# A change to a kernel

A Trainium2 kernel in raw Bass. Each change is traced through the code before it is run; then its result is given, and at the end why.

## The inputs

From the reference program:

~~~python
D_MODEL = 1024
BATCH = 1
SEQ = 256
DEPTH = 2
A_WIDTH = D_MODEL // 2
A_GROUPS = 4
A_GROUP_CH = A_WIDTH // A_GROUPS
A_CHUNK = 128
B_HEAD_DIM = 64
B_HEADS = (D_MODEL // 2) // B_HEAD_DIM
B_WIDTH = B_HEADS * B_HEAD_DIM
MOBA_BLOCK = 256
MOBA_TOPK = 3
MOBA_Q_CHUNK = 8
C_HEAD_DIM = 64
C_HEADS = D_MODEL // C_HEAD_DIM
C_WIDTH = C_HEADS * C_HEAD_DIM
DILATED_CONFIGS = ((128, 1), (512, 4), (2048, 16))
DIL_BLOCK = 128
EVEN_IN = 3 * A_WIDTH + 4 * B_WIDTH
EVEN_MIX = A_WIDTH + B_WIDTH
ODD_IN = 4 * C_WIDTH
N_EVEN = (DEPTH + 1) // 2
N_ODD = DEPTH // 2
NORM_EPS = 1e-6
kernel_name = "hybrid_gmlp_moba_dilated_trunk"
_drawn_inputs = setup_inputs
def setup_inputs(seed: int = 0) -> dict:
    key = jax.random.key(seed)
    ks = jax.random.split(key, 11)
    f32 = jnp.float32
    nrm = jax.random.normal
    return {
        "x": nrm(ks[0], (BATCH, SEQ, D_MODEL), f32),
        "norm_g": 1.0 + 0.05 * nrm(ks[1], (DEPTH, D_MODEL), f32),
        "final_norm_g": 1.0 + 0.05 * nrm(ks[2], (D_MODEL,), f32),
        "ab_w_in": nrm(ks[3], (N_EVEN, D_MODEL, EVEN_IN), f32) * D_MODEL ** -0.5,
        "ab_w_out": nrm(ks[4], (N_EVEN, EVEN_MIX, D_MODEL), f32) * EVEN_MIX ** -0.5,
        "gmlp_ln_g": 1.0 + 0.05 * nrm(ks[5], (N_EVEN, A_WIDTH), f32),
        "gmlp_ln_b": 0.02 * nrm(ks[6], (N_EVEN, A_WIDTH), f32),
        "gmlp_w_s": nrm(ks[7], (N_EVEN, A_GROUPS, A_CHUNK, A_CHUNK), f32) * A_CHUNK ** -0.5,
        "gmlp_b_s": 1.0 + 0.1 * nrm(ks[8], (N_EVEN, A_GROUPS, A_CHUNK), f32),
        "c_w_in": nrm(ks[9], (N_ODD, D_MODEL, ODD_IN), f32) * D_MODEL ** -0.5,
        "c_w_out": nrm(ks[10], (N_ODD, C_WIDTH, D_MODEL), f32) * C_WIDTH ** -0.5,
    }
def setup_inputs(seed=0):
    import zlib
    import numpy as np
    out = dict(_drawn_inputs(seed))
    spreads = {}
    factors = {'gmlp_ln_g': 6.24, 'gmlp_ln_b': 23.588, 'gmlp_b_s': 3.219}
    for name, (base, spread) in spreads.items():
        noise = np.random.default_rng([zlib.crc32(name.encode()), seed]).standard_normal(out[name].shape)
        drawn = base * np.exp(spread * noise) if base else spread * noise
        out[name] = __import__('jax').numpy.asarray(drawn.astype(out[name].dtype))
    for name, factor in factors.items():
        out[name] = (out[name] * factor).astype(out[name].dtype)
    return out
~~~

## The kernel

This version passes the check below. Parts that the changes do not touch are left out, as marked.

~~~python
import math
from contextlib import ExitStack
import concourse.bass as bass
from concourse import mybir
from concourse.alu_op_type import AluOpType as ALU
P = 128
SEQ = 256
TILES = SEQ // P
D = 1024
CHUNKS = D // P
BLOCK = 512
HALF_CHUNKS = CHUNKS // 2
HEAD = 64
EVEN_HEADS = 8
ODD_HEADS = 16
HEADS_OF_SET = 8
GROUPS = 4
EPS = 1e-6
SCALE = HEAD ** -0.5
MASKED = -1e30
GELU_C = math.sqrt(2.0 / math.pi)
GELU_A = 0.044715
RAW_SLOTS = 3
SPLIT_SLOTS = 9
SOON, AHEAD, RATE, MOST_TURNS, LAG = 4, 13, 2.0, 5.0, 2
HEADS_AT = (
# ... lines 27 to 36 left out
EVEN_AT = (
# ... lines 38 to 42 left out
NORM_AT = (
    (-13, ("residual", 0, 0)), (-10, ("residual", 0, 1)), (-6, ("scale", 0)), (-3, ("hidden", 0)),
    (-2, ("residual", 1, 0)), (4, ("residual", 1, 1)), (5, ("scale", 1)), (12, ("hidden", 1)),
)
ODD_AT = (
    (1, ("gating", 2)), (4, ("y_pair", 4)), (7, ("y_pair", 5)), (19, ("gating", 3)), (21, ("y_pair", 6)),
    (22, ("y_pair", 7)),
)
END_AT = (
    (12, ("residual", 2, 0)), (11, ("residual", 2, 1)), (7, ("scale", 2)), (9, ("residual", 3, 0)),
)
ROWS_AT, WINDOWS_AT = (3, -1)
KEYS_AGAIN_AT = (5, 6, 5)
KEYS_AGAIN_BY = ("act", "dve")
WARM = 12
def plan():
    halves, groups, items = [], [], []
    def whole(matrix, column, kind, place):
        g = len(groups)
        groups.append((kind, place))
        for part in range(2):
            h = len(halves)
            halves.append((matrix, part * HALF_CHUNKS, column))
            items.extend((g, h, q, None) for q in range(2))
    def output(matrix, parts):
        g = len(groups)
        groups.extend([("residual", 0), ("residual", 1)])
        for part in parts:
            h = len(halves)
            halves.extend((matrix, part * HALF_CHUNKS, c * BLOCK) for c in range(2))
            for tile in range(TILES):
                items.extend((g + tile, h + c, q, c) for c in range(2) for q in range(2))
    u, v, ga, q, k, vv, gb = (i * BLOCK for i in range(7))
    whole("even_in", vv, "value", 0)
    whole("even_in", q, "query", 0)
    whole("even_in", k, "key", 0)
    whole("even_in", v, "gelu", 1)
    whole("even_in", gb, "gate", 1)
    whole("even_in", u, "gelu", 0)
    whole("even_in", ga, "gate", 0)
    output("even_out", (1, 0))
    g, h = len(groups), len(halves)
    groups.extend([("value_tile", 0), ("value_tile", 1)])
    halves.extend(("odd_in", part * HALF_CHUNKS, 2 * D + c * BLOCK) for c in range(2) for part in range(2))
    for tile in range(TILES):
        items.extend((g + tile, h + i, q, i // 2) for i in range(4) for q in range(2))
    for c in range(2):
        whole("odd_in", c * BLOCK, "query", c)
        whole("odd_in", D + c * BLOCK, "key", c)
    for c in range(2):
        whole("odd_in", 3 * D + c * BLOCK, "gate", c)
    output("odd_out", (0, 1))
    return halves, groups, items
HALVES, GROUPS_OF_BANKS, ITEMS = plan()
FIRST_ODD = GROUPS_OF_BANKS.index(("value_tile", 0))
LAST_ITEM_OF_GROUP = {item[0]: n for n, item in enumerate(ITEMS)}
LAST_ITEM_OF_QUARTER = {2 * item[1] + item[2]: n for n, item in enumerate(ITEMS)}
VALUE_KINDS = ("value", "value_tile")
SPLIT_KINDS = ("query", "key")
def steps():
    out = []
    for quarter in range(4):
        if quarter:
            out += [("turned_x", 2 * quarter), ("turned_x", 2 * quarter + 1), ("round", quarter), ("rest", quarter)]
        else:
            out += [("turned_x", 0), ("first_round", 0), ("first_rest", 0), ("turned_x", 1), ("first_round", 1),
                    ("first_rest", 1)]
    split = 4
    first_item = {}
    for n, item in enumerate(ITEMS):
        first_item.setdefault(item[0], n)
    extra = {}
    def at(position, *what):
        extra.setdefault(position, []).extend(what)
    def heads(heads_set, start):
        for stage, places in zip(("values", "transpose", "scores"), HEADS_AT[heads_set]):
            for n, place in enumerate(places):
                at(start + place, (stage, heads_set * len(places) + n))
    at(2 * first_item[1] + ROWS_AT, ("rows", 0))
    at(2 * first_item[1] + WINDOWS_AT, ("windows", 0))
    even = 2 * first_item[3]
    heads(0, even)
    for place, step in EVEN_AT:
        at(even + place, step)
    odd = 2 * first_item[9]
    for place, step in NORM_AT:
        at(odd + place, step)
    for last_keys, place in zip((2, 12, 14), KEYS_AGAIN_AT):
        at(2 * first_item[last_keys + 1] + place, ("again", last_keys, 1))
    heads(1, 2 * first_item[13])
    heads(2, 2 * first_item[15])
    for place, step in ODD_AT:
        at(2 * first_item[16] + place, step)
    end = 2 * len(ITEMS)
    for place, step in END_AT:
        at(end - place, step)
    first_use = {}
    for n, item in enumerate(ITEMS):
        first_use.setdefault(2 * item[1] + item[2], n)
    freed, turns, rounded = {}, 0.0, []
    for n, item in enumerate(ITEMS):
        if n >= 2:
            turns = min(turns + (RATE if item[3] is None else RATE / 2), MOST_TURNS)
        for half in range(2):
            while half == 0 and n >= 2 and split < 2 * len(HALVES):
                soon = first_use[split] <= n + SOON
                before = split - SPLIT_SLOTS
                if before >= 0 and freed.get(before, n) > n - 1:
                    break
                if not soon and (turns < 1.0 or first_use[split] > n + AHEAD):
                    break
                if split == 6:
                    out.append(("squares", 0))
                out.append(("round", split))
                rounded.append(split)
                split += 1
                turns = max(turns - 1.0, -1.0)
            while rounded and (len(rounded) > LAG or first_use[rounded[0]] <= n + 1):
                out.append(("rest", rounded.pop(0)))
            out.extend(extra.pop(2 * n + half, ()))
            out.append(("product", n, half))
        if LAST_ITEM_OF_QUARTER[2 * item[1] + item[2]] == n:
            freed[2 * item[1] + item[2]] = n
        g = item[0]
        if LAST_ITEM_OF_GROUP[g] == n and GROUPS_OF_BANKS[g][0] not in ("gelu", "residual"):
            out.append(("evacuate", g))
            if GROUPS_OF_BANKS[g][0] == "value":
                out.append(("rows_copy", 0))
            if GROUPS_OF_BANKS[g][0] == "key":
                out.append(("again", g, 0))
    assert not extra, extra
    out.extend([("residual", 3, 1), ("scale", 3)])
    return out
def count_of_kind(kinds, group):
    return sum(k in kinds for k, _ in GROUPS_OF_BANKS[: group + 1])
def build(nc, x, x_turned, final_norm_g, ab_w_in, ab_w_out, gmlp_ln_g, gmlp_ln_b, gmlp_w_s, gmlp_b_s,
          c_w_in, c_w_out, out):
    fp32 = mybir.dt.float32
    fp32r = mybir.dt.float32r
    int32 = mybir.dt.int32
    ACT = mybir.ActivationFunctionType
    matrices = {"even_in": ab_w_in[0], "even_out": ab_w_out[0], "odd_in": c_w_in[0], "odd_out": c_w_out[0]}
# ... lines 185 to 187 left out
    N_HEADS = EVEN_HEADS + ODD_HEADS
    ctx = ExitStack()
    with ctx:
        def sb(name, shape, dtype=fp32):
            return ctx.enter_context(nc.sbuf_tensor(name, shape, dtype))
        def sem(name):
            return ctx.enter_context(nc.semaphore(name))
# ... lines 195 to 240 left out
        k_twice = (yT_lo, yT_lo, k_own)
# ... lines 242 to 249 left out
        banks = [ctx.enter_context(nc.psum_tensor(f"products{i}", [P, BLOCK], fp32)) for i in range(4)]
        score_banks = [ctx.enter_context(nc.psum_tensor(f"scores{i}", [P, BLOCK], fp32)) for i in range(2)]
        turn_bank = ctx.enter_context(nc.psum_tensor("turned", [P, BLOCK], fp32))
        value_bank = ctx.enter_context(nc.psum_tensor("attended", [P, BLOCK], fp32))
# ... lines 254 to 270 left out
        heads_high, heads_low = sem("heads_high"), sem("heads_low")
        low_cleared = sem("low_cleared")
        keys_twice = [sem(f"keys_twice{i}") for i in range(2)]
        const_pool = sem("const_pool")
        iota_ready, mask_count = sem("iota_ready"), sem("mask_count")
        mask_built = sem("mask_built")
# ... lines 277 to 292 left out
        def pair(group):
            return banks[2 * (group % 2)], banks[2 * (group % 2) + 1]
        def wait_emptied(engine, group):
            if GROUPS_OF_BANKS[group][0] in VALUE_KINDS:
                engine.wait_ge(act_emptied, count_of_kind(VALUE_KINDS, group))
            elif GROUPS_OF_BANKS[group][0] in SPLIT_KINDS:
                engine.wait_ge(heads_low, 2 * count_of_kind(SPLIT_KINDS, group))
            elif GROUPS_OF_BANKS[group][0] == "residual":
                engine.wait_ge(added, 2 * count_of_kind(("residual",), group))
            else:
                engine.wait_ge(dve_emptied, count_of_kind(("gate", "gelu"), group))
        def dve_emptied_before(group):
            return count_of_kind(("gate", "gelu"), group - 1)
        def tanh_writes_before(group):
            return TILES * dve_emptied_before(group)
        def value_column(head):
            return HEAD * (head if head < EVEN_HEADS else head - EVEN_HEADS)
        def rows_of(side):
            return slice(side * HEAD, (side + 1) * HEAD)
        def split_source(group):
            return (tanh[:, 0, :], tanh[:, 1, :]) if set_of_heads(group) == 0 else pair(group)
        def set_of_heads(group):
            return count_of_kind(SPLIT_KINDS, group - 1) // 2
        def heads_of(bank, side):
            return slice(4 * bank + side, 4 * bank + side + 3, 2)
        def y_place(n):
            first = (4, 6, 0, 2)[n] if n < HALF_CHUNKS else 2 * (n - HALF_CHUNKS)
            return first, (turn_bank if n in (1, 3, 7) else value_bank)
        def keys_again(engine, copy, group, i):
            heads_set = set_of_heads(group)
            to = k_twice[heads_set]
            engine.wait_ge(heads_high, 2 * count_of_kind(SPLIT_KINDS, group - 1) + i + 1)
            for side in range(2):
                last = copy(to[rows_of(1 - side), heads_of(i, side), :],
                            to[rows_of(side), heads_of(i, side), :].bitcast(fp32))
            last.then_inc(keys_twice[i], 1)
        block = ctx.enter_context(nc.Block())
        @block.sync
        def _(sp):
            for n, (matrix, chunk, column) in enumerate(HALVES):
                if n >= RAW_SLOTS:
                    sp.wait_ge(lo_ready, 2 * (n - RAW_SLOTS + 1))
                rows = matrices[matrix][chunk * P:(chunk + HALF_CHUNKS) * P, column:column + BLOCK]
                rows = rows.rearrange("(k p) c -> p k c", p=P)
                if n == 0:
                    sp.dma_start(w_raw[:, 0, 0], rows[:, 0]).then_inc(w_first[0], 16)
                    sp.dma_start(w_raw[:, 0, 1], rows[:, 1]).then_inc(w_first[1], 16)
                    sp.dma_start(w_raw[:, 0, 2:4], rows[:, 2:4]).then_inc(w_loaded[0], 16)
                    sp.dma_start(xT[:, 6:8], rest_of_x[:, 6:8]).then_inc(xT_loaded[4], 16)
                    continue
                if n == 1:
                    sp.dma_start(w_raw[:, 1, 0:2], rows[:, 0:2]).then_inc(w_first[2], 16)
                    sp.dma_start(w_raw[:, 1, 2:4], rows[:, 2:4]).then_inc(w_loaded[1], 16)
                    continue
                sp.dma_start(w_raw[:, n % RAW_SLOTS], rows).then_inc(w_loaded[n % RAW_SLOTS], 16)
                if n == 2:
                    for t in range(TILES):
                        sp.dma_start(h[:, t, :], x_tiles[t]).then_inc(x_loaded[t], 16)
                if n == 3:
                    sp.dma_start(wsT, gmlp_w_s[0]).then_inc(ws_loaded, 16)
                    sp.dma_start(ln_g, gmlp_ln_g.partition_broadcast(P)).then_inc(ln_loaded, 16)
                    sp.dma_start(ln_b, gmlp_ln_b.partition_broadcast(P)).then_inc(ln_loaded, 16)
                    sp.dma_start(bias_s[:], gmlp_b_s[0]).then_inc(bias_loaded, 16)
            for t in range(TILES):
                sp.wait_ge(scaled, 2 * TILES + t + 1)
                sp.dma_start(out_tiles[t][:, 0:BLOCK], hn[:, t, 0:BLOCK]).then_inc(stored, 16)
                sp.wait_ge(final_act, t + 1)
                sp.dma_start(out_tiles[t][:, BLOCK:D], hn[:, t, BLOCK:D]).then_inc(stored, 16)
            sp.wait_ge(stored, 16 * 2 * TILES)
        @block.gpsimd
        def _(pool):
            nc.gpsimd.memset(ones[:], 1.0).then_inc(ones_ready, 1)
            nc.gpsimd.memset(power[:], -0.5)
            nc.gpsimd.memset(ident[:], 0.0)
            nc.gpsimd.memset(mask_even[:], 0.0).then_inc(const_pool, 1)
            pool.wait_ge(const_pool, 1)
            nc.gpsimd.affine_select(out=ident[:], in_=ident[:], compare_op=ALU.not_equal, fill=1.0,
                                    base=0, pattern=[[-1, P]], channel_multiplier=1)
            nc.gpsimd.affine_select(out=mask_even[:, P:], in_=mask_even[:, P:], compare_op=ALU.is_ge,
                                    fill=MASKED, base=0, pattern=[[-1, P]],
                                    channel_multiplier=1).then_inc(const_pool, 1)
            nc.gpsimd.iota(rel_i, pattern=[[-1, 2 * P]], base=P + SEQ, channel_multiplier=1)
            nc.gpsimd.memset(in_window, 1.0).then_inc(iota_ready, 1)
            pool.wait_ge(iota_ready, 1)
            nc.gpsimd.affine_select(out=in_window, in_=in_window, compare_op=ALU.is_ge, fill=0.0, base=0,
                                    pattern=[[1, 2 * P]], channel_multiplier=-1).then_inc(iota_ready, 1)
            def root_of_squares(n):
                first, second = sumsq[:, n, 0:1], sumsq[:, n, 1:2]
                nth = n - TILES
                pool.wait_ge(squares, 2 * nth + 1)
                nc.gpsimd.tensor_scalar(first, first, EPS, None, ALU.add).then_inc(with_eps, 1)
                pool.wait_ge(squares, 2 * nth + 2)
                pool.wait_ge(with_eps, 2 * nth + 1)
                nc.gpsimd.tensor_tensor(first, first, second, ALU.add).then_inc(with_eps, 1)
                pool.wait_ge(with_eps, 2 * nth + 2)
                nc.gpsimd.tensor_tensor(rstd[:, n:n + 1], first, power[:], ALU.pow).then_inc(rstd_ready, 1)
            def first_root():
                pool.wait_ge(first_squares, TILES)
                nc.gpsimd.tensor_scalar(mean_square[:], mean_square[:], EPS, None, ALU.add).then_inc(rstd_parts, 1)
                pool.wait_ge(rstd_parts, 1)
                nc.gpsimd.tensor_tensor(rstd[:, 0:TILES], mean_square[:], power[:].to_broadcast([P, TILES]),
                                        ALU.pow).then_inc(rstd_parts, 1)
                pool.wait_ge(rstd_parts, 2)
                nc.gpsimd.tensor_scalar(half_rstd[:], rstd[:, 0:TILES], 0.5, None, ALU.mult).then_inc(rstd_parts, 1)
                nc.gpsimd.tensor_scalar(gelu_rstd[:], rstd[:, 0:TILES], math.sqrt(GELU_C * GELU_A), None, ALU.mult)
                nc.gpsimd.tensor_scalar(ln_eps[:], mean_square[:], 4 * EPS, None, ALU.mult)
                pool.wait_ge(rstd_parts, 3)
                nc.gpsimd.tensor_tensor(quarter_rstd2[:], half_rstd[:], half_rstd[:], ALU.mult).then_inc(rstd_parts, 1)
            pool.wait_ge(xT_loaded[0], 16)
            nc.gpsimd.tensor_copy(gain_of[:], first_gain).then_inc(gains_kept, 1)
            first_root()
            nc.gpsimd.memset(k_low[:].bitcast(fp32), 0.0).then_inc(low_cleared, 1)
            pool.wait_ge(ws_loaded, 16)
            nc.gpsimd.affine_select(out=wsT, in_=wsT, compare_op=ALU.is_ge, fill=0.0, base=0,
                                    pattern=[[0, GROUPS], [1, P]], channel_multiplier=-1).then_inc(ws_masked, 1)
            pool.wait_ge(mask_built, 1)
            nc.gpsimd.affine_select(out=mask_odd[:], in_=mask_odd[:], compare_op=ALU.is_ge, fill=MASKED,
                                    base=P, pattern=[[-1, 2 * P]], channel_multiplier=1).then_inc(mask_built, 1)
            for t in range(TILES):
                pool.wait_ge(stats2, t + 1)
                nc.gpsimd.tensor_tensor(meanvar[:, t, 1:2], meanvar[:, t, 1:2], ln_eps[:, t:t + 1],
                                        ALU.add).then_inc(ln_plus, 1)
                pool.wait_ge(ln_plus, 2 * t + 1)
                nc.gpsimd.tensor_tensor(rstd[:, 6 + t:7 + t], meanvar[:, t, 1:2], power[:],
                                        ALU.pow).then_inc(ln_plus, 1)
            root_of_squares(2)
            root_of_squares(3)
            pool.wait_ge(gated, 3)
            pool.dma_start(gain, final_norm_g[None, :].partition_broadcast(P)).then_inc(final_gain_loaded, 16)
            root_of_squares(4)
            root_of_squares(5)
        @block.scalar
        def _(act):
            nc.scalar.dma_start(first_x, x_turned[:, 0:2 * CHUNKS + SEQ]).then_inc(xT_loaded[0], 16)
            nc.scalar.dma_start(xT[:, 1:2], rest_of_x[:, 1:2]).then_inc(xT_loaded[1], 16)
            nc.scalar.dma_start(xT[:, 2:4], rest_of_x[:, 2:4]).then_inc(xT_loaded[2], 16)
            nc.scalar.dma_start(xT[:, 4:6], rest_of_x[:, 4:6]).then_inc(xT_loaded[3], 16)
            act.wait_ge(const_pool, 1)
            nc.scalar.activation(rstd[:, 0:1], power[:], ACT.Tanh)
            def square_sum(n, c):
                t = n % TILES
                nc.scalar.activation(tanh[:, t, :], h[:, t, c * BLOCK:(c + 1) * BLOCK], ACT.Square,
                                     scale=D ** -0.5, accum_out=sumsq[:, n, c:c + 1]).then_inc(squares, 1)
            def hidden_high(t):
                act.wait_ge(gains_kept, 1)
                for i, bank in enumerate((score_banks, (turn_bank, value_bank))[t]):
                    act.wait_ge(hidden_turned, 2 * t + i + 1)
                    for c in range(4):
                        gain_col = CHUNKS + 4 * i + c
                        last = nc.scalar.mul(hnT_hi[:, 4 * i + c, t * P:(t + 1) * P], bank[:, c * P:(c + 1) * P],
                                             gain_of[:, gain_col:gain_col + 1])
                    last.then_inc(hidden_hi, 1)
            for step in order:
                what, n = step[0], step[1]
                if what == "turned_x":
                    act.wait_ge(xT_loaded[0], 16)
# ... lines 449 to 459 left out
                elif what == "first_round":
                    act.wait_ge(w_first[n], 16)
                    nc.scalar.copy(w_hi[:, 0, n, :], w_raw[:, 0, n, :]).then_inc((first_hi, hi_ready)[n], 1)
                elif what == "rows_copy":
                    act.wait_ge(rows_turned, 1)
                    nc.scalar.copy(rstd_rows[:], turn_bank[:, 0:SEQ]).then_inc(rows_ready, 1)
                elif what == "round":
                    half, quarter = n // 2, n % 2
# ... lines 468 to 473 left out
                    part = slice(2 * quarter, 2 * quarter + 2)
                    nc.scalar.copy(w_hi[:, n % SPLIT_SLOTS, :, :],
                                   w_raw[:, half % RAW_SLOTS, part, :]).then_inc(hi_ready, 1)
                elif what == "evacuate":
                    kind, place = GROUPS_OF_BANKS[n]
                    act.wait_ge(products_done, LAST_ITEM_OF_GROUP[n] + 1)
                    if kind in SPLIT_KINDS:
                        to = (q_stack if kind == "query" else k_twice)[set_of_heads(n)]
                        for i, bank in enumerate(split_source(n)):
                            if set_of_heads(n) == 0:
                                act.wait_ge(heads_scaled, 2 * count_of_kind(SPLIT_KINDS, n - 1) + i + 1)
                            for side in range(2):
                                rows = rows_of(side)
                                last = nc.scalar.copy(to[rows, heads_of(i, side), :],
                                                      bank[rows, :].rearrange("p (a b) -> p a b", b=SEQ))
                            last.then_inc(heads_high, 1)
                            if kind == "key" and KEYS_AGAIN_BY[i] == "act" and set_of_heads(n) == 0:
                                keys_again(act, nc.scalar.copy, n, i)
                    elif kind == "value":
                        act.wait_ge(rstd_parts, 2)
                        for t, bank in enumerate(pair(n)):
                            last = nc.scalar.mul(v[:, t, 0:BLOCK], bank[:], rstd[:, t:t + 1])
                        last.then_inc(act_emptied, 1)
                    elif kind == "value_tile":
                        for c, bank in enumerate(pair(n)):
                            last = nc.scalar.mul(v[:, place, c * BLOCK:(c + 1) * BLOCK], bank[:], 0.5)
                        last.then_inc(act_emptied, 1)
                    elif kind == "gate":
                        if dve_emptied_before(n):
                            act.wait_ge(dve_emptied, dve_emptied_before(n))
                        for t, bank in enumerate(pair(n)):
                            half = half_rstd[:, t:t + 1] if n < FIRST_ODD else 0.5
                            if t == 0 and n < FIRST_ODD:
                                act.wait_ge(rstd_parts, 4)
                            nc.scalar.activation(tanh[:, t, :], bank[:], ACT.Tanh, scale=half).then_inc(tanh_ready, 1)
                elif what == "again" and KEYS_AGAIN_BY[step[2]] == "act" and set_of_heads(n):
                    keys_again(act, nc.scalar.copy, n, step[2])
                elif what == "gelu_inner":
                    act.wait_ge(products_done, LAST_ITEM_OF_GROUP[n] + 1)
                    if dve_emptied_before(n):
                        act.wait_ge(dve_emptied, dve_emptied_before(n))
                    act.wait_ge(rstd_parts, 4)
                    for t, bank in enumerate(pair(n)):
                        nc.scalar.activation(y[:, t, 0:BLOCK], bank[:], ACT.Square,
                                             scale=gelu_rstd[:, t:t + 1]).then_inc(squared, 1)
                elif what == "gelu_outer":
                    first = TILES * sum(k == "gelu" for k, _ in GROUPS_OF_BANKS[:n])
                    for t in range(TILES):
                        act.wait_ge(inner_ready, first + t + 1)
                        nc.scalar.activation(tanh[:, t, :], y[:, t, 0:BLOCK], ACT.Tanh,
                                             scale=rstd[:, t:t + 1]).then_inc(tanh_ready, 1)
                elif what == "scores":
                    act.wait_ge(masked, n + 1)
                    for t, (a, b) in enumerate(((0, P), (P, 3 * P))):
                        last = nc.scalar.activation(probs[:, n % 2, a:b], probs[:, n % 2, a:b], ACT.Exp,
                                                    scale=-1.0, bias=least[:, n, t:t + 1],
                                                    accum_out=den[:, n, t:t + 1])
                    last.then_inc(probs_ready, 1)
                elif what == "transpose":
                    act.wait_ge(probs_turned, n + 1)
                    if n >= 2:
                        act.wait_ge(values_done, n // 2)
                    nc.scalar.copy(probsT[:, n % 2, :], turn_bank[:, 0:3 * P]).then_inc(probsT_ready, 1)
                elif what == "y_pair":
                    act.wait_ge(y_turned, n + 1)
                    chunk, bank = y_place(n)
                    nc.scalar.copy(yT_hi[:, chunk:chunk + 2, :],
                                   bank[:].rearrange("p (a b) -> p a b", b=SEQ)).then_inc(y_hi, 1)
                elif what == "residual":
                    act.wait_ge(added, 2 * n + step[2] + 1)
                    if n or step[2]:
                        act.wait_ge(squares, 2 * n + step[2])
                    square_sum(n + 2, step[2])
                elif what == "hidden":
# ... lines 548 to 554 left out
        def _(dve):
            def chain(instruction, semaphore, value):
                instruction.then_inc(semaphore, 1)
                dve.wait_ge(semaphore, value)
            def windows():
# ... lines 560 to 569 left out
                chain(nc.vector.tensor_tensor(mask_odd[:], mask_odd[:], part_a, ALU.add), mask_count, 6)
                nc.vector.tensor_tensor(mask_odd[:], mask_odd[:], part_b, ALU.add).then_inc(mask_built, 1)
            def scale_tile(n, times):
                t = n % TILES
# ... lines 574 to 587 left out
            def hidden_low(t):
                dve.wait_ge(gains_kept, 1)
                for i, bank in enumerate((score_banks, (turn_bank, value_bank))[t]):
                    dve.wait_ge(hidden_hi, 2 * t + i + 1)
                    for c in range(4):
                        gain_col = CHUNKS + 4 * i + c
                        place = (slice(None), 4 * i + c, slice(t * P, (t + 1) * P))
                        last = nc.vector.scalar_tensor_tensor(
                            out=hnT_lo[place], in0=bank[:, c * P:(c + 1) * P], scalar=gain_of[:, gain_col:gain_col + 1],
                            in1=hnT_hi[place].bitcast(fp32), op0=ALU.mult, op1=ALU.subtract)
                    last.then_inc(hidden_ready, 1)
            for step in order:
                what, n = step[0], step[1]
                if what == "rest":
                    half, quarter = n // 2, n % 2
                    dve.wait_ge(hi_ready, n + 1)
                    part = slice(2 * quarter, 2 * quarter + 2)
                    nc.vector.tensor_tensor(w_lo[:, n % SPLIT_SLOTS, :, :], w_raw[:, half % RAW_SLOTS, part, :],
                                            w_hi[:, n % SPLIT_SLOTS, :, :].bitcast(fp32),
                                            ALU.subtract).then_inc(lo_ready, 1)
                elif what == "first_rest":
                    dve.wait_ge((first_hi, hi_ready)[n], 1)
                    nc.vector.tensor_tensor(w_lo[:, 0, n, :], w_raw[:, 0, n, :], w_hi[:, 0, n, :].bitcast(fp32),
                                            ALU.subtract).then_inc((first_lo, lo_ready)[n], 1)
                elif what == "turned_x":
                    dve.wait_ge(xT_hi, n + 1)
                    nc.vector.scalar_tensor_tensor(
                        out=hnT_lo[:, n, :], in0=xT[:, n, :] if n else xT_0, scalar=first_gain[:, n:n + 1],
                        in1=hnT_hi[:, n, :].bitcast(fp32), op0=ALU.mult, op1=ALU.subtract).then_inc(xT_lo, 1)
                elif what == "again" and KEYS_AGAIN_BY[step[2]] == "dve":
                    keys_again(dve, nc.vector.tensor_copy, n, step[2])
                elif what == "evacuate" and GROUPS_OF_BANKS[n][0] in SPLIT_KINDS:
                    heads_set = set_of_heads(n)
                    banks_before = 2 * count_of_kind(SPLIT_KINDS, n - 1)
                    if heads_set == 0:
                        dve.wait_ge(products_done, LAST_ITEM_OF_GROUP[n] + 1)
                        dve.wait_ge(rows_ready, 1)
                        if banks_before:
                            dve.wait_ge(heads_high, banks_before)
                            dve.wait_ge(heads_low, banks_before)
                        for i, bank in enumerate(pair(n)):
                            nc.vector.tensor_tensor(
                                tanh[:, i, :].rearrange("p (a b) -> p a b", b=SEQ),
                                bank[:].rearrange("p (a b) -> p a b", b=SEQ),
                                rstd_rows[:].unsqueeze(1).to_broadcast([P, 2, SEQ]), ALU.mult).then_inc(heads_scaled, 1)
                    if GROUPS_OF_BANKS[n][0] == "key":
                        dve.wait_ge(low_cleared, 1)
                        if heads_set:
                            dve.wait_ge(scores_done, HEADS_OF_SET * heads_set)
                    for i, bank in enumerate(split_source(n)):
                        dve.wait_ge(heads_high, banks_before + i + 1)
                        for side in range(2):
                            rows, those = rows_of(side), heads_of(i, side)
                            if GROUPS_OF_BANKS[n][0] == "query":
                                high = q_stack[heads_set][rows, those, :]
                                to = q_stack[heads_set][rows_of(1 - side), those, :]
                            else:
                                high = k_twice[heads_set][rows, those, :]
                                to = k_low[rows, those, :]
                            last = nc.vector.tensor_tensor(to, bank[rows, :].rearrange("p (a b) -> p a b", b=SEQ),
                                                           high.bitcast(fp32), ALU.subtract)
                        last.then_inc(heads_low, 1)
# ... lines 650 to 716 left out
                elif what == "scores":
# ... lines 718 to 721 left out
                    if n == EVEN_HEADS:
                        dve.wait_ge(mask_built, 2)
                    if n >= 2:
                        dve.wait_ge(probs_turned, n - 1)
# ... lines 726 to 760 left out
        def _(pe):
            def turn(to, of):
                return nc.tensor.matmul(to, of, ident[:], is_transpose=True, start=True, stop=True)
            def hidden_turn(t):
                for i, bank in enumerate((score_banks, (turn_bank, value_bank))[t]):
                    pe.wait_ge(scaled, 2 * t + i + 1)
                    for c in range(4):
                        last = turn(bank[:, c * P:(c + 1) * P], hn[:, t, (4 * i + c) * P:(4 * i + c + 1) * P])
                    last.then_inc(hidden_turned, 1)
            pe.wait_ge(ones_ready, 1)
            for _ in range(WARM):
                nc.tensor.matmul(value_bank[:, 0:P], ones[:], ones[:], start=True, stop=True)
            started = set()
            pairs_valued = pairs_turned = 0
            for step in order:
                what, n = step[0], step[1]
                if what == "product":
# ... lines 778 to 781 left out
                    if half_item == 0:
                        if n:
                            pe.wait_ge(lo_ready, 2 * half + quarter + 1)
                        if group >= 2 and group not in started:
                            wait_emptied(pe, group - 2)
                        started.add(group)
                        if kind == "residual":
                            layer = 0 if matrix == "even_out" else 1
                            pairs = [y_place(i)[0] for i in range(HALF_CHUNKS * layer, HALF_CHUNKS * (layer + 1))]
                            pe.wait_ge(y_lo, HALF_CHUNKS * layer + pairs.index(chunk0 + 2 * quarter) + 1)
                        if kind == "value_tile":
                            pe.wait_ge(hidden_ready, 2 * place + (chunk0 > 0) + 1)
                    hi, lo = (yT_hi, yT_lo) if kind == "residual" else (hnT_hi, hnT_lo)
                    r = 2 * quarter + half_item
                    chunk = chunk0 + r
                    if kind == "value":
                        pe.wait_ge(xT_lo, chunk + 1)
                        if n == 0 and half_item == 1:
                            pe.wait_ge(lo_ready, 1)
                    slot = (2 * half + quarter) % SPLIT_SLOTS
                    begins = chunk == (HALF_CHUNKS if matrix == "even_out" else 0)
                    ends = chunk == (HALF_CHUNKS - 1 if matrix == "even_out" else CHUNKS - 1)
                    if kind in ("query", "key"):
                        for c in range(4):
# ... lines 806 to 808 left out
                            nc.tensor.matmul(to, wh, hi[:, chunk, :], start=begins and c % 2 == 0, stop=False,
                                             skip_group_check=True)
                            nc.tensor.matmul(to, wh, lo[:, chunk, :], start=False, stop=False,
                                             skip_group_check=True)
                            last = nc.tensor.matmul(to, wl, hi[:, chunk, :], start=False, stop=ends,
                                                    skip_group_check=True)
                    else:
                        if side is None:
                            targets = [(t, pair(group)[t]) for t in range(TILES)]
                        else:
                            targets = [(place, pair(group)[side])]
                        if n == 0 and half_item == 0:
                            pe.wait_ge(first_hi, 1)
                            for wait, x_part, w_part in ((None, hi, w_hi), (None, lo, w_hi), (first_lo, hi, w_lo)):
                                if wait is not None:
                                    pe.wait_ge(wait, 1)
                                for t, to in targets:
                                    nc.tensor.matmul(to[:], x_part[:, 0, t * P:(t + 1) * P], w_part[:, 0, 0, :],
                                                     start=wait is None and x_part is hi, stop=False)
                            continue
                        for t, to in targets:
                            rows = slice(t * P, (t + 1) * P)
                            xh, xl = hi[:, chunk, rows], lo[:, chunk, rows]
                            nc.tensor.matmul(to[:], xh, w_hi[:, slot, half_item, :], start=begins, stop=False)
                            nc.tensor.matmul(to[:], xl, w_hi[:, slot, half_item, :], start=False, stop=False)
                            last = nc.tensor.matmul(to[:], xh, w_lo[:, slot, half_item, :], start=False, stop=ends)
                    if half_item == 1:
                        last.then_inc(products_done, 1)
                elif what == "scores":
                    heads_set, i = divmod(n, HEADS_OF_SET)
                    if n in (0, EVEN_HEADS):
                        pe.wait_ge(act_emptied, 1 if n == 0 else 1 + TILES)
                    if i % 4 == 0:
                        pe.wait_ge(keys_twice[i // 4], heads_set + 1)
                        pe.wait_ge(heads_low, 4 * heads_set + 2 + i // 4 + 1)
                    if n >= 2:
                        pe.wait_ge(masked, n - 1)
                    q, k = q_stack[heads_set], k_twice[heads_set]
                    bank = score_banks[n % 2]
                    for t, (a, b) in enumerate(((0, P), (P, 3 * P))):
                        queries, keys = slice(t * P, (t + 1) * P), slice(0, b - a)
                        nc.tensor.matmul(bank[:, a:b], q[:, i, queries], k[:, i, keys], start=True, stop=False)
                        last = nc.tensor.matmul(bank[:, a:b], q[:, i, queries], k_low[:, i, keys],
                                                start=False, stop=True)
                    last.then_inc(scores_done, 1)
                elif what == "transpose":
                    pe.wait_ge(probs_ready, n + 1)
                    if n >= 1:
                        pe.wait_ge(probsT_ready, n)
                    for i in range(3):
                        last = turn(turn_bank[:, i * P:(i + 1) * P], probs[:, n % 2, i * P:(i + 1) * P])
                    last.then_inc(probs_turned, 1)
                elif what == "values":
                    pe.wait_ge(probsT_ready, 2 * n + 2)
                    if n >= 1:
                        pe.wait_ge(attended, n)
                    if pairs_turned:
                        pe.wait_ge(y_lo, pairs_turned)
                    pairs_valued = n + 1
                    for a in range(2):
# ... lines 869 to 876 left out
                elif what == "mix":
                    pe.wait_ge(ws_masked, 1)
                    pe.wait_ge(v_normed, n + 1)
                    pe.wait_ge(masked, EVEN_HEADS)
                    for g in range(GROUPS):
                        cols = slice(BLOCK + g * P, BLOCK + (g + 1) * P)
# ... lines 883 to 885 left out
                elif what == "y_pair":
                    chunk, bank = y_place(n)
                    pe.wait_ge(gated, n // 2 + 1)
                    same_bank = [i for i in range(n) if y_place(i)[1] is bank]
                    if same_bank:
                        pe.wait_ge(y_lo, same_bank[-1] + 1)
                    if bank is value_bank:
                        pe.wait_ge(attended, pairs_valued)
                        pairs_turned = n + 1
                    else:
                        pe.wait_ge(probsT_ready, EVEN_HEADS if n < HALF_CHUNKS else N_HEADS)
                    for c in range(2):
                        for t in range(TILES):
# ... lines 899 to 901 left out
                elif what == "rows":
                    pe.wait_ge(const_pool, 2)
                    pe.wait_ge(rstd_parts, 2)
                    for t in range(TILES):
                        last = nc.tensor.matmul(turn_bank[:, t * P:(t + 1) * P],
                                                rstd[:, t:t + 1].to_broadcast([P, P]), ident[:], start=True, stop=True)
                    last.then_inc(rows_turned, 1)
                elif what == "hidden":
                    if n == 0:
                        pe.wait_ge(mixed, TILES)
                    hidden_turn(n)
_NAMES = ("x", "x_turned", "final_norm_g", "ab_w_in", "ab_w_out", "gmlp_ln_g", "gmlp_ln_b", "gmlp_w_s",
          "gmlp_b_s", "c_w_in", "c_w_out")
def kernel(**inputs):
# ... lines 916 to 925 left out
    for name in _NAMES:
        a = np.ascontiguousarray(laid[name])
        arrays[f"in_{name}"] = a
        args.append(nc.dram_tensor(f"in_{name}", a.shape, mybir.dt.from_np(a.dtype), kind="ExternalInput").ap())
    out = nc.dram_tensor("out_0", (1, SEQ, D), mybir.dt.float32, kind="ExternalOutput").ap()
# ... lines 931 to 934 left out
~~~

## The check

Each version is built for the chip and then run in the instruction-level simulator with its race detector on. The run must end, and the outputs must be finite and agree with the reference within bounds. A version can fail by a data race, a semaphore race, a deadlock, NaN or inf, wrong values, a read of memory that it has not written, or a refusal by the build. The simulator fills memory that was never written with NaN and refuses most reads of bytes that still belong to an earlier tile. The race detector takes semaphore waits and drains, with what follows from them, as order. Queue order serves between TensorE's matmuls and transposes, except in the row-tile case below; on another engine it does not order a compute instruction's write after an earlier compute instruction's read, whatever the distance. It also counts as data races, when nothing orders them, two engines on one PSUM bank and 32-partition quadrant, reads included; two matmuls from different row tiles of one tiling mode into one bank and quadrant; and two Pool instructions in which different Q7 cores both read or both write the same 16 partitions, the cores being counted from each operand's start partition. A wait on an engine's compute instruction covers its earlier compute instructions. Most reads of SBUF or PSUM bytes last written under another tensor's name are refused, padding included.

## Change 1, to the kernel above

~~~diff
--- before.py
+++ after.py
@@ -52,8 +52,6 @@
     (12, ("residual", 2, 0)), (11, ("residual", 2, 1)), (7, ("scale", 2)), (9, ("residual", 3, 0)),
 )
 ROWS_AT, WINDOWS_AT = (3, -1)
-KEYS_AGAIN_AT = (5, 6, 5)
-KEYS_AGAIN_BY = ("act", "dve")
 WARM = 12
 def plan():
     halves, groups, items = [], [], []
@@ -97,6 +95,7 @@
 FIRST_ODD = GROUPS_OF_BANKS.index(("value_tile", 0))
 LAST_ITEM_OF_GROUP = {item[0]: n for n, item in enumerate(ITEMS)}
 LAST_ITEM_OF_QUARTER = {2 * item[1] + item[2]: n for n, item in enumerate(ITEMS)}
+KEY_GROUPS = [g for g, (kind, _) in enumerate(GROUPS_OF_BANKS) if kind == "key"]
 VALUE_KINDS = ("value", "value_tile")
 SPLIT_KINDS = ("query", "key")
 def steps():
@@ -127,8 +126,6 @@
     odd = 2 * first_item[9]
     for place, step in NORM_AT:
         at(odd + place, step)
-    for last_keys, place in zip((2, 12, 14), KEYS_AGAIN_AT):
-        at(2 * first_item[last_keys + 1] + place, ("again", last_keys, 1))
     heads(1, 2 * first_item[13])
     heads(2, 2 * first_item[15])
     for place, step in ODD_AT:
@@ -168,8 +165,6 @@
             out.append(("evacuate", g))
             if GROUPS_OF_BANKS[g][0] == "value":
                 out.append(("rows_copy", 0))
-            if GROUPS_OF_BANKS[g][0] == "key":
-                out.append(("again", g, 0))
     assert not extra, extra
     out.extend([("residual", 3, 1), ("scale", 3)])
     return out
@@ -408,6 +403,8 @@
             pool.wait_ge(mask_built, 1)
             nc.gpsimd.affine_select(out=mask_odd[:], in_=mask_odd[:], compare_op=ALU.is_ge, fill=MASKED,
                                     base=P, pattern=[[-1, 2 * P]], channel_multiplier=1).then_inc(mask_built, 1)
+            for i in range(2):
+                keys_again(pool, nc.gpsimd.tensor_copy, KEY_GROUPS[0], i)
             for t in range(TILES):
                 pool.wait_ge(stats2, t + 1)
                 nc.gpsimd.tensor_tensor(meanvar[:, t, 1:2], meanvar[:, t, 1:2], ln_eps[:, t:t + 1],
@@ -417,6 +414,9 @@
                                         ALU.pow).then_inc(ln_plus, 1)
             root_of_squares(2)
             root_of_squares(3)
+            for group in KEY_GROUPS[1:]:
+                for i in range(2):
+                    keys_again(pool, nc.gpsimd.tensor_copy, group, i)
             pool.wait_ge(gated, 3)
             pool.dma_start(gain, final_norm_g[None, :].partition_broadcast(P)).then_inc(final_gain_loaded, 16)
             root_of_squares(4)
@@ -487,8 +487,6 @@
                                 last = nc.scalar.copy(to[rows, heads_of(i, side), :],
                                                       bank[rows, :].rearrange("p (a b) -> p a b", b=SEQ))
                             last.then_inc(heads_high, 1)
-                            if kind == "key" and KEYS_AGAIN_BY[i] == "act" and set_of_heads(n) == 0:
-                                keys_again(act, nc.scalar.copy, n, i)
                     elif kind == "value":
                         act.wait_ge(rstd_parts, 2)
                         for t, bank in enumerate(pair(n)):
@@ -506,8 +504,6 @@
                             if t == 0 and n < FIRST_ODD:
                                 act.wait_ge(rstd_parts, 4)
                             nc.scalar.activation(tanh[:, t, :], bank[:], ACT.Tanh, scale=half).then_inc(tanh_ready, 1)
-                elif what == "again" and KEYS_AGAIN_BY[step[2]] == "act" and set_of_heads(n):
-                    keys_again(act, nc.scalar.copy, n, step[2])
                 elif what == "gelu_inner":
                     act.wait_ge(products_done, LAST_ITEM_OF_GROUP[n] + 1)
                     if dve_emptied_before(n):
@@ -614,8 +610,6 @@
                     nc.vector.scalar_tensor_tensor(
                         out=hnT_lo[:, n, :], in0=xT[:, n, :] if n else xT_0, scalar=first_gain[:, n:n + 1],
                         in1=hnT_hi[:, n, :].bitcast(fp32), op0=ALU.mult, op1=ALU.subtract).then_inc(xT_lo, 1)
-                elif what == "again" and KEYS_AGAIN_BY[step[2]] == "dve":
-                    keys_again(dve, nc.vector.tensor_copy, n, step[2])
                 elif what == "evacuate" and GROUPS_OF_BANKS[n][0] in SPLIT_KINDS:
                     heads_set = set_of_heads(n)
                     banks_before = 2 * count_of_kind(SPLIT_KINDS, n - 1)
~~~

### Trace

1. The diff, hunk by hunk.
- Constants: `KEYS_AGAIN_AT` and `KEYS_AGAIN_BY` go; `KEY_GROUPS` is added.
- `steps()`: the ("again", g, 1) and ("again", g, 0) steps go.
- Pool, after the `mask_odd` select: `keys_again` for `KEY_GROUPS[0]`, i = 0, 1. It touches `k_twice[0]`, `heads_high` and `keys_twice[i]`.
- Pool, after `root_of_squares(3)`: the same for the two odd key groups, on `k_twice[1]` and `k_twice[2]`.
- ScalarE: both `keys_again` calls go. VectorE: its "again" branch goes. Each removed call takes its `heads_high` wait and its `keys_twice` increment with it; both reappear on Pool.

2. Group numbers from `plan()`: 0 value, 1 query, 2 key, 3 gelu, 4 gate, 5 gelu, 6 gate, 7 and 8 residual, 9 and 10 value_tile, 11 query, 12 key, 13 query, 14 key, 15 and 16 gate, 17 and 18 residual. `KEY_GROUPS` = [2, 12, 14], which agrees with the removed `(2, 12, 14)`. `set_of_heads` gives 1//2 = 0, 3//2 = 1 and 5//2 = 2. `k_twice = (yT_lo, yT_lo, k_own)`.

3. Semaphore counts. The wait is `2 * count_of_kind(SPLIT_KINDS, group - 1) + i + 1`.
- Group 2 waits for `heads_high` 3 and 4, group 12 for 7 and 8, group 14 for 11 and 12.
- ScalarE alone increments `heads_high`, twice per split group: group 1 gives 1 and 2, group 2 gives 3 and 4, on to group 14 with 11 and 12. Each wait names the right bank.
- `keys_twice[i]` now has one producer, Pool, three increments in set order. TensorE waits `keys_twice[i // 4] >= heads_set + 1`, so values 1, 2, 3 each name one increment. No semaphore race arises.

4. Are the operands legal on Pool? Both operands are views of `to`, that is `yT_lo` or `k_own`. `split_source` and the PSUM banks are not touched by `keys_again`. Only the `banks`, `score_banks`, `turn_bank` and `value_bank` tensors are printed as PSUM, and `yT_lo` feeds matmuls as an input, so it is in SBUF. The start partitions are 0 and 64. The allocation lines 195 to 240 are left out, and with them the dtype of `yT_lo`. The `.bitcast(fp32)` on the source suggests an fp32r destination; the Trainium skill does not say whether a Pool copy may write that dtype. The printed Pool write to `k_low` goes through `.bitcast(fp32)`, while the new copy writes `to` directly. A refusal by the build stays possible and unproved.

5. The two copies of one call, with numbers. For i = 0, `heads_of(0, 0)` = slice(0, 3, 2) = heads 0, 2 and `heads_of(0, 1)` = heads 1, 3.
- Copy A (side 0) reads partitions 0 to 63, heads 0, 2, and writes partitions 64 to 127, heads 0, 2.
- Copy B (side 1) reads partitions 64 to 127, heads 1, 3, and writes partitions 0 to 63, heads 1, 3.
- For i = 1, copies C and D do the same on heads 4, 6 and 5, 7.
Do any two share bytes? A writes even heads, B reads and writes odd heads; the columns are disjoint. There is no read after write in bytes among the four.

6. The check's Pool rule: two unordered instructions race where different Q7 cores both read, or both write, the same 16 partitions, cores counted from each operand's start partition. The Trainium skill, "GPSIMD Engine Reference", states that each core serves 16 partitions and that consecutive Pool instructions are no barrier between cores.
- A reads 0 to 63 with cores 0 to 3 and writes 64 to 127 with cores 0 to 3. B reads 64 to 127 and writes 0 to 63, again with cores 0 to 3.
- A and B: the read sets are disjoint, and so are the write sets. A's write and B's read of 64 to 127 are not a pair of reads or a pair of writes, and both use core 0 for 64 to 79. This pair is clean.
- A and C, B and D: the same partitions with the same cores. Clean as well.

7. The neighbours on Pool are another matter, because they start at partition 0 and span all 128 partitions. The instruction in front of A is `affine_select(out=mask_odd[:], in_=mask_odd[:], ... channel_multiplier=1).then_inc(mask_built, 1)`. It reads and writes partitions 64 to 79 with core 4. Copy A writes partitions 64 to 79 with core 0, and B reads them with core 0. Different cores both write, and both read, the same 16 partitions.

8. Does a wait order A after that select? Between them stands only `wait_ge(heads_high, 3)`. Pool does not wait for `mask_built` 2. The indirect route: VectorE waits `mask_built >= 2` only `if n == EVEN_HEADS`, in the scores of head 8, far later. `heads_high` 3 follows from ScalarE's `products_done` and `heads_scaled` 3 waits, whose printed history holds `rows_ready`, hence `rstd_parts` 2 and `const_pool` 2. That covers Pool only up to the second instruction of `first_root`. The `k_low` memset (`low_cleared`, awaited by VectorE after the `heads_scaled` increments), the `wsT` select and the `mask_odd` select are not covered. Nothing printed orders A after them.

9. The following neighbour may have the same gap. After D comes `wait_ge(stats2, 1)` and the add on `meanvar[:, 0, 1:2]`. Whether `stats2` 1 follows from `keys_twice[1]` depends on lines 650 to 716, which are left out. This pair is left open; step 8 already stands without it.

10. The odd sets. `root_of_squares(3)` ends with the `pow` into `rstd` that increments `rstd_ready`; groups 12 and 14 depend on `hidden` and so plausibly on it through `scale_tile`, partly left out. Overwriting `yT_lo` for set 1 is ordered through `heads_high` 7, which follows `products_done` of group 12 and so all earlier matmuls.

11. Deadlock? Pool reaches the first call after `mask_built` 1 ("windows" at 2·4 − 1 = 7) and `ws_loaded`, neither of which needs scores. `stats2` is awaited after the copies, and TensorE's scores need only the copies. The odd copies need `heads_high` 7 to 12, from groups 11 to 14. Set 1's scores start at `2 * first_item[13]` and need group 12's copies only, which come before Pool's waits for 11 and 12. `gated` 3 is awaited afterwards. No cycle appears.

12. Weighing. Counts, values and liveness hold. A refusal over the destination dtype would come first but rests on unseen lines. The unordered pair of step 8, the full-width `mask_odd` select against copy A whose output starts at partition 64, falls under the check's Pool rule on every schedule, since no wait covers it. The forecast is a data race at the first `keys_again` on Pool.

Verdict before the run: it fails with a data race (chance of passing: 12 in 100).

### Result

The version failed with a data race.

~~~text
RaceCondition: Serialization hazard (Pool instruction with Q7 core 4 writing SBUF partitions 64-79 then Pool instruction with Q7 core 0 writing SBUF partitions 64-79): the earlier instruction is Pool instruction #24 and engine Pool is only synchronized with Pool instructions through #18 when the current instruction issues; two Q7 cores both reading, or both writing, the same 16 SBUF partitions at the same time can corrupt data and hang the Pool engine (seen on trn2 hardware). Make the Pool engine wait for the earlier instruction's completion before it issues the current one.
Earlier instruction:
I-177 :  PL TensorScalarAffineSelect out=[dt.float32@mask_odd_set:[[256, 128], [1, 256]]] in=[R[Pool_val_-246811958_178], dt.float32@mask_odd_set:[[256, 128], [1, 256]]] base=128 pattern=[[-1, 256]] channel_multiplier=1 compare_op=AluOpType.is_ge fill_value=nan  update:S[mask_built]++1
Current instruction:
I-181 :  PL TensorCopy wait:S[heads_high]>=3 out=[dt.float32r@yT_lo_set+131072:[[2048, 64], [512, 2], [1, 256]]] in=[dt.float32@yT_lo_set:[[2048, 64], [512, 2], [1, 256]]] 
~~~

## Trying a fix

Steps 7 and 8 found this: #24 is the `mask_odd` select (core 4), `heads_high>=3` belongs to copy A (core 0), and #18 is as far as Pool is covered. `mask_built` 2 must precede A; self-waits also close step 9's possible gap and both edges of the odd copies.

~~~diff
--- before.py
+++ after.py
@@ -404,6 +404,8 @@
             nc.gpsimd.affine_select(out=mask_odd[:], in_=mask_odd[:], compare_op=ALU.is_ge, fill=MASKED,
                                     base=P, pattern=[[-1, 2 * P]], channel_multiplier=1).then_inc(mask_built, 1)
+            pool.wait_ge(mask_built, 2)
             for i in range(2):
                 keys_again(pool, nc.gpsimd.tensor_copy, KEY_GROUPS[0], i)
+            pool.wait_ge(keys_twice[1], 1)
             for t in range(TILES):
                 pool.wait_ge(stats2, t + 1)
@@ -415,7 +417,9 @@
             root_of_squares(2)
             root_of_squares(3)
+            pool.wait_ge(rstd_ready, 2)
             for group in KEY_GROUPS[1:]:
                 for i in range(2):
                     keys_again(pool, nc.gpsimd.tensor_copy, group, i)
+            pool.wait_ge(keys_twice[1], 3)
             pool.wait_ge(gated, 3)
             pool.dma_start(gain, final_norm_g[None, :].partition_broadcast(P)).then_inc(final_gain_loaded, 16)
~~~

Each boundary between full-width Pool work and the half-width copies now waits on the last Pool instruction before it, which covers the earlier ones. Counts are `mask_built` 2, `keys_twice[1]` 1 and 3, `rstd_ready` 2; later increments follow each wait on Pool. The waits name work already issued, so they add no cycle. The remaining risk is a later hazard in left-out lines, hidden by the early stop. Chance of passing: 86 in 100.

The patched version passed the check.

The run confirms that `mask_built` 2 closes the reported pair, and that the copies pass on Pool; it was a simulator run, and the patched version was not run on a chip. The fault is cured. The other three waits were not tested alone, so none is shown to be needed; the one on `rstd_ready` is likely implied already. Given up is at most the overlap of Pool instructions across those four boundaries, as far as other waits did not already exclude it.

## Why change 1 failed

The rule comes from the check: different Q7 cores that both read, or both write, the same 16 partitions must be ordered, even in different tensors. In the passing kernel the same select stood on Pool, but ScalarE and VectorE made the copies, so no Pool instruction starting at partition 64 followed it.

The Trainium skill, "GPSIMD Engine Reference", confirms that consecutive Pool instructions are no barrier. On trn2 the hazard has been seen to corrupt data and hang the engine; whether the cores meet depends on timing, and this version was not run on a chip.

The trace in hindsight. Steps 7 and 8 decided it.

Step 11 is false in "TensorE's scores need only the copies": they also wait on `act_emptied`, `heads_low` and `masked`. Its "`heads_high` 7 to 12, from groups 11 to 14" is false as well: by step 3's count group 11 gives 5 and 6, and the values the odd copies wait for, 7, 8, 11 and 12, come from groups 12 and 14. Step 8's "only up to the second instruction of `first_root`" holds for the indirect route, but Pool's own `wait_ge(rstd_parts, 3)` covers the third; the select stays uncovered.

The result settles step 4: the destination is `float32r` and the build accepted it. Step 9's pair after the last copy rested on left-out lines and was not reached; the patched version orders it by `pool.wait_ge(keys_twice[1], 1)`, whether or not `stats2` already did. Step 10 rested on `scale_tile`, step 11 on `HEADS_AT`, both left out in part or whole; the passing run bears out step 11's finding of no deadlock.

To carry over. When an instruction is moved onto Pool, work out for it and for its Pool neighbours which Q7 core serves each 16 partitions, counted from each operand's start. Where it and an earlier or later Pool instruction both read, or both write, the same 16 partitions with different cores, check that waits order the two, even in different tensors.
